# A change to a kernel

A Trainium2 kernel in raw Bass. Each change is traced through the code before it is run; then its result is given, and at the end why.

## The inputs

From the reference program:

~~~python
D_MODEL = 1024
BATCH = 1
SEQ = 512
DEPTH = 1
D_MIX = D_MODEL
D_ATTN = D_MIX // 2
D_LRU = D_MIX - D_ATTN
HEAD_DIM = 64
N_ATTN_HEADS = D_ATTN // HEAD_DIM
N_LRU_BLOCKS = 8
LRU_BLOCK = D_LRU // N_LRU_BLOCKS
CONV_WIDTH = 4
LRU_C = 8.0
Q_BLOCK = 128
N_GROUPS = 4
EXPERTS_PER_GROUP = 4
N_EXPERTS = N_GROUPS * EXPERTS_PER_GROUP
TOP_K_IN_GROUP = 2
D_EXPERT = D_MODEL // 2
LN_EPS = 1e-5
RMS_EPS = 1e-6
NEG_INF = -1e30
DEEPNORM_ALPHA = (2.0 * DEPTH) ** 0.25
DEEPNORM_BETA = (8.0 * DEPTH) ** -0.25
D_IN = 3 * D_ATTN + N_ATTN_HEADS + 2 * D_LRU
_first_inputs = first_inputs
_narrow_inputs = first_inputs
GRID_W = 64
CTX_LEN = 256
NA_HEADS = 8
NA_WIN_R = 8
NA_WIN_C = 16
GQA_HEADS = 8
GQA_KV_HEADS = 2
ROPE_THETA = 10000.0
N_EXPERTS_2 = 32
TOP_K = 4
D_FF = D_MODEL
SWIGLU_LIMIT = 7.0
SWIGLU_ALPHA = 1.702
EXPERT_BLOCK = 128
NORM_EPS = 1e-6
NA_WIDTH = NA_HEADS * HEAD_DIM
GQA_WIDTH = GQA_HEADS * HEAD_DIM
GQA_KV_WIDTH = GQA_KV_HEADS * HEAD_DIM
def setup_inputs(seed=0):
    out = dict(first_inputs(seed))
    for name, value in second_inputs(seed + 1).items():
        if name != "x":
            out[name + "_2"] = value
    return out
def setup_inputs(seed=0):
    import zlib
    import numpy as np
    out = dict(_drawn_inputs(seed))
    spreads = {}
    factors = {'ctx_2': 6.953,
     'c_ctx_2': 2.818,
     'b_mod_2': 8.0,
     'g_pre_mix_2': 8.0,
     'g_post_mix_2': 8.0,
     'g_pre_ffn_2': 8.0,
     'g_post_ffn_2': 28.038,
     'rpb_2': 51.382,
     'g_qnorm_2': 8.0,
     'g_knorm_2': 8.0,
     'b_router_2': 47.466,
     'b_gu_2': 43.319,
     'b_dn_2': 64.0}
    for name, (base, spread) in spreads.items():
        noise = np.random.default_rng([zlib.crc32(name.encode()), seed]).standard_normal(out[name].shape)
        drawn = base * np.exp(spread * noise) if base else spread * noise
        out[name] = __import__('jax').numpy.asarray(drawn.astype(out[name].dtype))
    for name, factor in factors.items():
        out[name] = (out[name] * factor).astype(out[name].dtype)
    return out
~~~

## The kernel

This version passes the check below. Parts that the changes do not touch are left out, as marked.

~~~python
from collections import namedtuple
from contextlib import ExitStack, contextmanager
import concourse.bass as bass
from concourse import mybir
F32 = mybir.dt.float32
F32R = mybir.dt.float32r
I32 = mybir.dt.int32
U32 = mybir.dt.uint32
ALU = mybir.AluOpType
ACT = mybir.ActivationFunctionType
AX = mybir.AxisListType
P = 128
D = 1024
KD = D // P
T = 512
TT = T // P
CTX = 256
TC = CTX // P
HD = 64
NH = 8
DA = 512
ALPHA = 2.0 ** 0.25
NEG = -1e30
SLOTS = 6
HI_SLOTS = 3
# ... lines 26 to 32 left out
def chain(eng, sem):
    count = [0]
    def link(ins):
        count[0] += 1
        ins.then_inc(sem, 1)
        eng.wait_ge(sem, count[0])
    return link
@contextmanager
def stage(nc):
    before = nc.snapshot_sems()
# ... lines 43 to 48 left out
def sems(nc, ctx, prefix, *names):
    return namedtuple("Semaphores", names)(*[nc.alloc_semaphore(name=f"{prefix}_{n}") for n in names])
def stream_sems(nc, ctx, prefix, used=None, after=None, offset=0):
    s = Parts()
    s.hi_made = nc.alloc_semaphore(name=f"{prefix}_hi_made")
    s.lo_made = nc.alloc_semaphore(name=f"{prefix}_lo_made")
    s.chunk_used = used if used is not None else nc.alloc_semaphore(name=(f"{prefix}_chunk_used"))
    s.after, s.offset = after, offset
    s.landed = [nc.alloc_semaphore(name=(f"{prefix}_landed{i}")) for i in range(SLOTS)]
    return s
def used_by(s, c, per=0, j=0):
    return s.after[c] if s.after is not None else per * j + (c + 1 + s.offset)
def load_chunk(sp, k, s, src, c, per=0, j=0):
    if per or c >= SLOTS:
        sp.wait_ge(s.chunk_used, used_by(s, c - SLOTS, per, j))
    dst = k.ring[:, c % SLOTS, :]
    if len(src.shape) == 3:
        dst = dst.rearrange("p (a b) -> p a b", a=src.shape[1])
    sp.dma_start(dst, src).then_inc(s.landed[c % SLOTS], 16)
def landed(eng, s, c, per=0, j=0):
    eng.wait_ge(s.landed[c % SLOTS], (per // SLOTS) * 16 * j + 16 * (c // SLOTS + 1))
def make_hi(act, k, s, c, per=0, j=0):
    landed(act, s, c, per, j)
    if per or c >= HI_SLOTS:
        act.wait_ge(s.chunk_used, used_by(s, c - HI_SLOTS, per, j))
    act.activation(k.hi_ring[:, c % HI_SLOTS, :], k.ring[:, c % SLOTS, :], ACT.Copy).then_inc(s.hi_made, 1)
def make_lo(dve, k, s, c, per=0, j=0):
    dve.wait_ge(s.hi_made, per * j + c + 1)
    raw = k.ring[:, c % SLOTS, :]
    dve.tensor_tensor(k.ring_lo[:, c % SLOTS, :], raw, k.hi_ring[:, c % HI_SLOTS, :].bitcast(F32),
                      ALU.subtract).then_inc(s.lo_made, 1)
def chunk_halves(pe, k, s, c, width, per=0, j=0):
    pe.wait_ge(s.lo_made, per * j + c + 1)
# ... lines 82 to 87 stand in the diff
            ("conv_b", a["conv_b"].rearrange("o (j p) -> (o j) p", p=P)),
            ("b_rg", a["b_rg"].rearrange("o (j p) -> (o j) p", p=P)),
            ("b_ig", a["b_ig"].rearrange("o (j p) -> (o j) p", p=P)),
# ... lines 91 to 98 left out
    at = 0
# ... lines 100 to 103 left out
def col(k, name, j=0, n=1):
    at = COLUMNS[name][0] + j
    return k.cols[:, at:at + n]
def setup(nc, k, a):
    rows, nrows = column_rows(a)
# ... lines 109 to 121 stand in the diff
        def _(pool):
            link = chain(pool, s.done)
            link(pool.memset(k.ident[:], 0.0))
            pool.affine_select(out=k.ident[:], in_=k.ident[:], compare_op=ALU.not_equal, fill=1.0, base=0,
# ... lines 126 to 139 left out
            link(pool.iota(k.half_row[0:32, :], pattern=[[0, 1]], base=0, channel_multiplier=1,
                      allow_small_or_imprecise_dtypes=True))
            link(pool.iota(k.half_row[32:64, :], pattern=[[0, 1]], base=0, channel_multiplier=1,
# ... lines 143 to 151 stand in the diff
            act.activation(k.silu[:], k.cols[:, COLUMNS["c1"][0]:COLUMNS["c1"][0] + 3 * KD],
                           ACT.Sigmoid).then_inc(s.sig, 1)
# ... lines 154 to 258 stand in the diff
        s = sems(nc, ctx, name, "rows", "chain", "ready", "root", "done", "stored")
        at = k.small
        stats = at[:, 0:ntt * halves * 6].rearrange("p (t h s) -> p t h s", t=ntt, s=6)
        aggr = at[:, 64:64 + 2 * ntt].rearrange("p (t s) -> p t s", s=2)
# ... lines 263 to 265 left out
        block = ctx.enter_context(nc.Block())
        @block.sync
        def _(sp):
            if gain is not None:
                sp.dma_start(gain_t, gain.partition_broadcast(P)).then_inc(s.rows, 16)
            if bias is not None:
                sp.dma_start(bias_t, bias.partition_broadcast(P)).then_inc(s.rows, 16)
            if store is not None:
                for t in range(ntt):
                    sp.wait_ge(s.done, t + 1)
                    sp.dma_start(store[t], dst[:, t, :]).then_inc(s.stored, 16)
                sp.wait_ge(s.stored, 16 * ntt)
# ... lines 278 to 311 left out
        def _(act):
            act.wait_ge(s.ready, 1)
            act.activation(rstd, inv, ACT.Sqrt).then_inc(s.root, 1)
def turn(nc, k, name, src, ntt, nk, scale, shift, hi, lo, plain=None):
    n = ntt * P
    with stage(nc) as ctx:
        s = sems(nc, ctx, name, "turned", "whole", "hi", "lo")
        whole = k.pair[:, :, 0:n]
        block = ctx.enter_context(nc.Block())
        @block.tensor
        def _(pe):
            for i in range(nk):
                if i >= 2:
                    pe.wait_ge(s.whole, i - 1)
                for t in range(ntt):
                    ins = pe.transpose(k.psum[:, i % 2, t * P:(t + 1) * P], src[:, t, i * P:(i + 1) * P], k.ident[:])
                ins.then_inc(s.turned, 1)
# ... lines 329 to 347 left out
        def _(dve):
            if plain is None:
                for i in range(nk):
                    dve.wait_ge(s.hi, i + 1)
                    dve.tensor_tensor(lo[:, i, :], whole[:, i % 2, :], hi[:, i, :].bitcast(F32),
                                      ALU.subtract).then_inc(s.lo, 1)
# ... lines 354 to 357 left out
        for use in ch["uses"]:
            count = use["tokens"] // P if use["kind"] == "T" else ch["width"] // P
            outs += [(n, use, i) for i in range(count)]
    after = [sum(o[0] <= n for o in outs) for n in range(len(chunks))]
# ... lines 362 to 364 left out
        stored = [nc.alloc_semaphore(name=f"{name}_stored{i}") for i in range(4)] if stores else []
        ss = stream_sems(nc, ctx, name, used=s.multiplied, after=after)
        block = ctx.enter_context(nc.Block())
        @block.sync
        def _(sp):
            for dst, src in loads:
                sp.dma_start(dst, src).then_inc(s.rows, 16)
            if rows is not None:
                sp.dma_start(rows[0], rows[1]).then_inc(s.rows, 16)
            for n, ch in enumerate(chunks):
                load_chunk(sp, k, ss, ch["src"], n)
# ... lines 376 to 456 left out
        block = ctx.enter_context(nc.Block())
        @block.sync
        def _(sp):
            sp.dma_start(w, a["w_in"][0, :, first:first + NH].rearrange("(k p) n -> p k n", p=P),
                         allow_slow_non_contiguous=True).then_inc(s.loaded, 16)
            sp.dma_start(b_f, a["b_f"].rearrange("o h -> h o")).then_inc(s.loaded, 16)
        @block.tensor
        def _(pe):
            pe.wait_ge(s.split, 2)
            for kk in range(KD):
                ins = split3(pe, k.psum[0:NH, 0, :], (w_hi[:, kk, :], w_lo[:, kk, :]),
                             [x[:, kk, :] for x in u], kk == 0, kk == KD - 1)
            ins.then_inc(s.multiplied, 1)
        @block.scalar
        def _(act):
            act.wait_ge(s.multiplied, 1)
            act.wait_ge(s.loaded, 32)
            act.activation(z, k.psum[0:NH, 0, :], ACT.Identity, bias=b_f).then_inc(s.biased, 1)
            act.wait_ge(s.biased, 1)
            act.wait_ge(s.biased, 2)
            act.activation(t1, t1, ACT.Exp, scale=-1.0).then_inc(s.exp, 1)
# ... lines 478 to 493 left out
def rg_lru(nc, k, a, xb, gb, xc, r, ig, gl, out):
    NJ = DA // P
    HW = HD
    with stage(nc) as ctx:
# ... lines 498 to 503 left out
        block = ctx.enter_context(nc.Block())
        @block.gpsimd
        def _(pool):
            pool.memset(xb[:, :, 0:3], 0.0)
            pool.memset(w_r, 0.0)
            pool.memset(w_i, 0.0).then_inc(s.zeroed, 1)
        @block.sync
        def _(sp):
            sp.wait_ge(s.zeroed, 1)
            for w, t in (("w_rg", w_r), ("w_ig", w_i)):
                for half in range(2):
                    rows = slice(half * HW, (half + 1) * HW)
                    for j in range(NJ):
                        sp.dma_start(t[rows, j, rows], a[w][0, 2 * j + half]).then_inc(s.loaded, 16)
# ... lines 518 to 563 left out
        def _(pe):
            pe.wait_ge(s.loaded, 16 * 4 * NJ)
            pe.wait_ge(s.conv, 1)
            for i, (w, j) in enumerate((w, j) for w in (w_r, w_i) for j in range(NJ)):
                pe.matmul(k.psum[:, i, :], w[:, j, :], xc[:, j, :], start=True, stop=True).then_inc(s.gates, 1)
        @block.scalar
        def _(act):
            act.wait_ge(s.lam, 1)
            act.activation(e, e, ACT.Exp, scale=-1.0).then_inc(s.lam_exp, 1)
            for i, (t, b, j) in enumerate((t, b, j) for t, b in ((r, "b_rg"), (ig, "b_ig")) for j in range(NJ)):
                act.wait_ge(s.gates, i + 1)
                act.activation(t[:, j, :], k.psum[:, i, :], ACT.Sigmoid, bias=col(k, b, j)).then_inc(s.gated, 1)
            act.wait_ge(s.cubic, 1)
            act.activation(flat(gl), flat(gl), ACT.Tanh, scale=0.7978845608028654).then_inc(s.tanh, 1)
# ... lines 578 to 580 left out
            for j in range(NJ):
                act.activation(xc[:, j, :], r[:, j, :], ACT.Tanh, scale=rate[:, j:j + 1]).then_inc(s.tanh_a, 1)
            act.wait_ge(s.tanh_a, NJ)
            for j in range(NJ):
# ... lines 585 to 591 stand in the diff
    with stage(nc) as ctx:
# ... lines 593 to 600 stand in the diff
                if u >= 2:
                    pe.wait_ge(s.exp_done, u - 1)
                for cols, lhs, rhs, start, stop in units[u]["products"]:
                    ins = pe.matmul(logits[:, u % 2, cols], lhs, rhs, start=start, stop=stop)
                ins.then_inc(s.scored, 1)
            def turn_probs(u):
                pe.wait_ge(s.exp_done, u + 1)
                for i, (g0, g1) in enumerate(groups[u]):
# ... lines 609 to 614 left out
                    ins.then_inc(s.turned, 1)
            def mix(u):
                pe.wait_ge(s.turned_read, upto[u])
                if u >= 2:
                    pe.wait_ge(s.put, u - 1)
# ... lines 620 to 622 left out
                                    start=g == 0, stop=g == blocks - 1)
                ins.then_inc(s.mixed, 1)
            score(0)
# ... lines 626 to 635 stand in the diff
            def find_max(u):
                dve.wait_ge(s.scored, u + 1)
                if units[u]["bias"] is not None:
                    bias = units[u]["bias"]
# ... lines 640 to 645 left out
            def put(u):
                dve.wait_ge(s.exp_done, u + 1)
                dve.reciprocal(inverse[:, u % 4:u % 4 + 1], total[:, u % 4:u % 4 + 1]).then_inc(s.inverted, 1)
                dve.wait_ge(s.mixed, u + 1)
                dve.wait_ge(s.inverted, u + 1)
                dve.tensor_scalar(units[u]["out"], k.psum[:, 6 + u % 2, 0:HD], inverse[:, u % 4:u % 4 + 1], None,
# ... lines 652 to 661 stand in the diff
                act.wait_ge(s.max_ready, u + 1)
                if u >= 2:
                    act.wait_ge(s.turned, upto[u - 2])
                if u >= 4:
                    act.wait_ge(s.put, u - 3)
                n = units[u]["n"]
                act.activation(probs[:, u % 2, 0:n], logits[:, u % 2, 0:n], ACT.Exp,
                               bias=neg_max[:, u % 2:u % 2 + 1],
                               accum_out=total[:, u % 4:u % 4 + 1]).then_inc(s.exp_done, 1)
            def read_turned(u):
                if u >= 2:
                    act.wait_ge(s.mixed, u - 1)
                for i, (g0, g1) in enumerate(groups[u]):
                    m = upto[u] - len(groups[u]) + i
                    act.wait_ge(s.turned, m + 1)
# ... lines 677 to 683 left out
def lru_norm(nc, k, lru, squares, hi, lo):
    NJ = DA // P
    with stage(nc) as ctx:
        s = sems(nc, ctx, "lrn", "squared", "summed", "chain", "mean", "root", "whole", "hi", "lo")
        rstd = k.pair[:, 0, :]
        block = ctx.enter_context(nc.Block())
        @block.vector
        def _(dve):
# ... lines 692 to 694 left out
            dve.wait_ge(s.summed, 1)
# ... lines 696 to 705 left out
        def _(pe):
            pe.wait_ge(s.squared, 1)
            for j in range(NJ):
                ins = pe.matmul(k.psum[:, 0, :], k.ones[:], squares[:, j, :], start=j == 0, stop=j == NJ - 1)
            ins.then_inc(s.summed, 1)
        @block.scalar
        def _(act):
            act.wait_ge(s.mean, 1)
            act.activation(rstd, rstd, ACT.Sqrt).then_inc(s.root, 1)
            for j in range(NJ):
# ... lines 716 to 725 stand in the diff
    xn = area(0, TT, D)
    u = (area(4096, KD, T, F32R), area(8192, KD, T, F32R))
# ... lines 728 to 732 left out
    def put_f(dst, j0, offset=0, scale=1.0):
        def put(act, link, psum, i):
            return act.activation(dst[:, j0 + i, offset:offset + T], psum, ACT.Copy, scale=scale)
        return put
    def put_t(dst, c0):
        def put(act, link, psum, i):
            return act.activation(dst[:, i, c0:c0 + 256], psum[:, 0:256], ACT.Copy)
# ... lines 740 to 743 left out
    for first, kind, put in ((gate0, "F", lambda h: put_f(xb, 2 * h, 3)), (gate0 + DA, "F", lambda h: put_f(gb, 2 * h)),
                             (0, "F", lambda h: put_f(q, 2 * h, scale=HD ** -0.5)), (DA, "F", lambda h: put_f(kf, 2 * h)),
                             (2 * DA, "T", lambda h: put_t(v, 256 * h))):
# ... lines 747 to 753 left out
    probs, turned, o = area(0, 2, T), area(1024, 2, T), area(2048, TT, DA)
    units = []
    for h in range(NH):
        rows, j = slice(HD * (h % 2), HD * (h % 2) + HD), h // 2
        for t in range(TT):
            n = (t + 1) * P
            units.append(dict(
                products=[(slice(0, n), q[rows, j, t * P:n], kf[rows, j, 0:n], True, False),
                          (slice(0, n), k.neg_sel[:, h, :], cum[:, 0:n], False, False),
# ... lines 763 to 769 stand in the diff
    turn(nc, k, "t1a", on, TT, 4, col(k, "g_attn", 0, 4), None, mixed[0][:, 0:4, :], mixed[1][:, 0:4, :])
    lru_norm(nc, k, lru, area(4096, 4, T), mixed[0][:, 4:8, :], mixed[1][:, 4:8, :])
    out_projection(nc, k, "out1", a["w_out"][0], mixed, k.gate_rows[0:1, :], k.arena[:, 0:D])
    normalise(nc, k, "n1b", k.x, TT, D, k.x, True, 1e-5, gain=a["ln1_g"][0], bias=a["ln1_b"][0])
def out_projection(nc, k, name, w, mixed, gate_dram, gate):
    def put(h):
        cols = slice(256 * h, 256 * (h + 1))
        def step(dve, link, psum, i):
            tmp = quarter(k, i)
            link(dve.tensor_tensor(tmp, psum[:, 0:256], gate[:, cols], ALU.mult))
            return dve.scalar_tensor_tensor(out=k.x[:, i, cols], in0=k.x[:, i, cols], scalar=ALPHA,
                                            in1=tmp, op0=ALU.mult, op1=ALU.add)
        return step
# ... lines 783 to 790 left out
def route(nc, k, name, u, routers, experts, top, groups):
    E, G = experts, groups
    W = E + G
    R = k.route
    NI = R.max_items + 1
    with stage(nc) as ctx:
        s = sems(nc, ctx, name, "loaded", "scored", "chain", "gexp_in", "gexp", "wexp_in", "wexp", "chosen",
                 "ranked", "slots", "listed")
        at = [0]
# ... lines 800 to 810 left out
        w, bias, logits = take(KD, W), take(W), take(TT, W)
# ... lines 812 to 822 left out
        block = ctx.enter_context(nc.Block())
        @block.sync
        def _(sp):
            c = 0
            for ws, bs in routers:
                n = ws.shape[1]
                sp.dma_start(w[:, :, c:c + n], ws.rearrange("(k p) n -> p k n", p=P),
                             allow_slow_non_contiguous=True).then_inc(s.loaded, 16)
                sp.dma_start(bias[:, c:c + n], bs.partition_broadcast(P)).then_inc(s.loaded, 16)
                c += n
# ... lines 833 to 854 left out
        def _(act):
            if G:
                act.wait_ge(s.gexp_in, 1)
                act.activation(g_shift, g_shift, ACT.Exp).then_inc(s.gexp, 1)
            act.wait_ge(s.wexp_in, 1)
            act.activation(shifted, shifted, ACT.Exp).then_inc(s.wexp, 1)
# ... lines 861 to 961 left out
    def area(first, n, cols, dtype=F32):
# ... lines 963 to 968 left out
    gate, line, sig, prod = (k.arena[:, 7168 + 512 * i:7680 + 512 * i] for i in range(4))
# ... lines 970 to 982 left out
        ss = stream_sems(nc, ctx, name, offset=SLOTS)
        block = ctx.enter_context(nc.Block())
# ... lines 985 to 1306 left out
def combine(nc, k, name, top, y, gate_dram=None):
# ... lines 1308 to 1311 left out
    gate = k.rows[:, 0, :]
    with stage(nc) as ctx:
        s = sems(nc, ctx, name, "rows", "added", "chain")
        landed_y = [nc.alloc_semaphore(name=(f"{name}_y{i}")) for i in range(NB)]
        block = ctx.enter_context(nc.Block())
        @block.sync
        def _(sp):
            if gate_dram is not None:
                sp.dma_start(gate, gate_dram[0].partition_broadcast(P)).then_inc(s.rows, 16)
# ... lines 1321 to 1326 left out
        def _(dve):
# ... lines 1328 to 1330 left out
            for t in range(TT):
# ... lines 1332 to 1340 left out
                        dve.tensor_scalar(total[:, t, :], got[:, m % NB, :], wt, None, ALU.mult).then_inc(s.added, 1)
                if gate_dram is not None:
                    dve.wait_ge(s.added, (t + 1) * top)
# ... lines 1344 to 1358 stand in the diff
                        second=[(1, a["w_e_up"][0], 0, 0)], down=a["w_e_down"][0], bias=None, down_bias=None, swiglu=False,
                        scale=k.mod["sc2"], shift=k.mod["sh2"], x=k.xn_dram, y=k.y_dram)
    experts(nc, k, "e1", m)
    combine(nc, k, "c1", 2, k.y_dram, k.gate_rows[1:2, :])
    normalise(nc, k, "n1c", k.x, TT, D, k.x, True, 1e-5, gain=a["ln2_g"][0], bias=a["ln2_b"][0])
GRID_W = 64
GRID_H = T // GRID_W
WIN_R, WIN_C = 8, 16
RPB_R, RPB_C = 2 * WIN_R - 1, 2 * WIN_C - 1
RPB_PAD = 64
RPB_SIZE = NH * RPB_R * RPB_C + 2 * RPB_PAD
NDR = 14
KV = 128
# ... lines 1372 to 1378 left out
def load_tiles(nc, k, name, loads):
    with stage(nc) as ctx:
        s = sems(nc, ctx, name, "loaded")
        block = ctx.enter_context(nc.Block())
        @block.sync
        def _(sp):
            for dst, src in loads:
                sp.dma_start(dst, src).then_inc(s.loaded, 16)
            sp.wait_ge(s.loaded, 16 * len(loads))
# ... lines 1388 to 1390 left out
        s = sems(nc, ctx, name, "loaded", "chain", "mean", "root")
# ... lines 1392 to 1396 left out
        block = ctx.enter_context(nc.Block())
        @block.sync
        def _(sp):
            sp.dma_start(g, gain.partition_broadcast(P)).then_inc(s.loaded, 16)
        @block.scalar
        def _(act):
            act.wait_ge(s.mean, 1)
            act.activation(rstd, mean, ACT.Sqrt).then_inc(s.root, 1)
# ... lines 1405 to 1435 left out
def neighbour_bias(nc, k, a, table, mask):
    size = NH * RPB_R * RPB_C
    zeros = k.small[0:1, 0:RPB_PAD]
    with stage(nc) as ctx:
# ... lines 1440 to 1442 left out
        block = ctx.enter_context(nc.Block())
# ... lines 1444 to 1464 left out
        def _(sp):
# ... lines 1466 to 1471 left out
            for half in range(2):
                for h in range(NH):
                    first = RPB_PAD + (h * RPB_R + 1 - half) * RPB_C + WIN_C - 1 - (GRID_W - 1)
                    src = bass.AP(k.rpb_pad.tensor, first, [[1, GRID_W], [RPB_C, NDR], [1, GRID_W]])
# ... lines 1476 to 1495 left out
def add_gated(nc, k, name, y, gate_dram):
    gate = k.rows[:, 0, :]
    with stage(nc) as ctx:
        s = sems(nc, ctx, name, "loaded", "scaled")
        block = ctx.enter_context(nc.Block())
        @block.sync
        def _(sp):
            sp.dma_start(gate, gate_dram[0].partition_broadcast(P)).then_inc(s.loaded, 16)
        @block.vector
        def _(dve):
            dve.wait_ge(s.loaded, 16)
            for t in range(TT):
                dve.tensor_tensor(y[:, t, :], y[:, t, :], gate, ALU.mult).then_inc(s.scaled, 1)
            for t in range(TT):
# ... lines 1510 to 1528 stand in the diff
    normalise(nc, k, "n2c", ctx_x, TC, D, ctx_n, False, 1e-6)
    turn(nc, k, "t2c", ctx_n, TC, KD, k.mod["scc"], k.mod["shc"], *uc)
    KEYS = T + CTX
    ka, va, kvb = area(16384, 4, KEYS), area(19456, TT + TC, DA), area(22528, TT + TC, 2 * KV)
    qa, qb = area(0, 4, T), area(2048, TT, DA)
    def use_f(dst, j0, first, uu, tokens, scale=1.0):
        return dict(kind="F", u=uu, tokens=tokens, put=lambda act, link, psum, i: act.activation(
            dst[:, j0 + i, first:first + tokens], psum[:, 0:tokens], ACT.Copy, scale=scale))
    def use_t(dst, t0, c0, uu, tokens):
        return dict(kind="T", u=uu, tokens=tokens, put=lambda act, link, psum, i: act.activation(
            dst[:, t0 + i, c0:c0 + 256], psum[:, 0:256], ACT.Copy))
    staged = [0]
    def use_gate(branch, c0):
        def put(act, link, psum, i):
            staged[0] += 1
            return act.activation(quarter(k, staged[0] - 1), psum[:, 0:256], ACT.Sigmoid)
        return dict(kind="T", u=u, tokens=T, put=put,
                    store=lambda i: k.branch_gates[branch, i * P:(i + 1) * P, c0:c0 + 256])
    w = a["w_in_2"][0]
    at, chunks = 0, []
# ... lines 1549 to 1585 left out
    probs = k.rows[:, :, 0:KEYS]
    turned = k.arena[:, 2048:2048 + 2 * KEYS].rearrange("p (b g n) -> p b g n", b=2, n=P)
    units = []
    for h in range(NH):
        rows, j = slice(HD * (h % 2), HD * (h % 2) + HD), h // 2
# ... lines 1591 to 1599 left out
    units = []
    for h in range(NH):
        kv = h // 4
        rows = slice(HD * kv, HD * kv + HD)
        for t in range(TT):
            q = qbt[rows, h % 4, t * P:(t + 1) * P]
            units.append(dict(
                products=[(slice(0, T), q, kbt[rows, 0, 0:T], True, True),
                          (slice(T, KEYS), q, kbt[rows, 0, T:KEYS], True, True)],
                bias=None, n=KEYS, v=[kvb[:, g, KV + HD * kv:KV + HD * kv + HD] for g in range(TT + TC)],
# ... lines 1610 to 1616 left out
    gates = [area(4096, TT, D), area(8192, TT, D)]
    def put_z(branch, c0):
        def put(dve, link, psum, i):
            out = z[:, i, c0:c0 + 512]
            if branch == 0:
                return dve.tensor_tensor(out, psum, gates[0][:, i, c0:c0 + 512], ALU.mult)
            tmp = k.pair[:, i % 2, :]
            link(dve.tensor_tensor(tmp, psum, gates[1][:, i, c0:c0 + 512], ALU.mult))
            return dve.tensor_tensor(out, out, tmp, ALU.add)
# ... lines 1626 to 1637 left out
def copy_tiles(nc, k, name, dst, src):
    with stage(nc) as ctx:
        block = ctx.enter_context(nc.Block())
        @block.vector
# ... lines 1642 to 1655 stand in the diff
    normalise(nc, k, "n2f", f, TT, D, f, False, 1e-6, gain=a["g_post_ffn_2"][0])
    add_gated(nc, k, "ag3", f, k.gate_rows[3:4, :])
def program(nc, a, out, stop=None, start=None):
    with ExitStack() as ctx:
        def sb(name, shape, dtype=F32):
            return ctx.enter_context(nc.sbuf_tensor("sb_" + name, shape, dtype))
        k = Parts()
        def sb_twice(name, shape):
            at = -(-nc.sbuf_base // 32) * 32
            return sb(name, shape), nc.alloc_sbuf_tensor_at(f"sb_{name}_r", shape, F32R, offset=at)
        k.ring, k.ring_lo = sb_twice("ring", [P, SLOTS, CHUNK])
        k.hi_ring = sb("hi_ring", [P, HI_SLOTS, CHUNK], F32R)
        k.x = sb("x", [P, TT, D])
        k.ident, k.ones, k.before, k.causal = (sb(n, [P, P]) for n in ("ident", "ones", "before", "causal"))
        k.neg_sel = sb("neg_sel", [NH, NH, P])
        k.iota, k.token, k.half_row = sb("iota", [P, P]), sb("token", [P, TT]), sb("half_row", [64, 1])
        k.rows = sb("rows", [P, 2, D])
        k.pair = sb("pair", [P, 2, 512])
# ... lines 1674 to 1682 stand in the diff
        k.route.expert_i, k.route.expert_f = sb("expert_i", [P, 48], I32), sb("expert_f", [P, 48])
        k.route.ids, k.route.dest = sb("ids", [P, 48], I32), sb("dest", [P, 48], I32)
        k.route.last, k.route.weight = sb("last", [P, 1], I32), sb("weight", [P, TT, 4])
        k.branch_gates = nc.dram_tensor("branch_gates", (2, T, D), F32).ap()
# ... lines 1687 to 1693 stand in the diff
            if start is not None:
                start = None if stage_name == start else start
                continue
# ... lines 1697 to 1700 left out
def finish(nc, k, out):
    with stage(nc) as ctx:
        stored = nc.alloc_semaphore(name="stored")
        block = ctx.enter_context(nc.Block())
        @block.sync
        def _(sp):
            sp.dma_start(out.rearrange("o (t p) d -> p (o t) d", p=P), k.x[:]).then_inc(stored, 16)
            sp.wait_ge(stored, 16)
# ... lines 1709 to 1713 left out
def kernel(**inputs):
# ... lines 1715 to 1720 left out
    for name, value in values.items():
        value = _np.ascontiguousarray(value)
        arrays[f"in_{name}_dram"] = value
        aps[name] = nc.dram_tensor(f"in_{name}_dram", value.shape, mybir.dt.from_np(value.dtype),
                                   kind="ExternalInput").ap()
# ... lines 1726 to 1729 left out
~~~

## The check

Each version is built for the chip and then run in the instruction-level simulator with its race detector on. The run must end, and the outputs must be finite and agree with the reference within bounds. A version can fail by a data race, a semaphore race, a deadlock, NaN or inf, wrong values, a read of memory that it has not written, or a refusal by the build. The simulator fills memory that was never written with NaN and refuses most reads of bytes that still belong to an earlier tile.

## Change 1, to the kernel above

~~~diff
--- before.py
+++ after.py
@@ -82,6 +82,7 @@
     hi = k.hi_ring[:, c % HI_SLOTS, :].rearrange("p (a b) -> p a b", b=width)
     lo = k.ring_lo[:, c % SLOTS, :].rearrange("p (a b) -> p a b", b=width)
     return hi, lo
+NBIAS = 6 * KD
 COLUMNS = {}
 def column_rows(a):
     rows = [("conv_w", a["conv_w"].rearrange("o w (j p) -> (o w j) p", p=P)),
@@ -109,13 +110,17 @@
     with stage(nc) as ctx:
         s = sems(nc, ctx, "set", "loaded", "x_loaded", "made", "turned", "copied", "sig", "done", "silu")
         row_tile = k.arena[0:nrows, 0:P]
-        turned = k.psum[:, 0, 0:nrows]
+        bias_tile = k.arena[0:2 * NBIAS, P:2 * P]
+        turned, bias_turned = k.psum[:, 0, 0:nrows], k.psum[:, 1, 0:2 * NBIAS]
         block = ctx.enter_context(nc.Block())
         @block.sync
         def _(sp):
             for name, ap in rows:
                 at, n = COLUMNS[name]
                 sp.dma_start(row_tile[at:at + n, :], ap).then_inc(s.loaded, 16)
+            for i, b in enumerate(("b_ada", "b_mod_2")):
+                sp.dma_start(bias_tile[i * NBIAS:(i + 1) * NBIAS, :],
+                             a[b].rearrange("o (j p) -> (o j) p", p=P)).then_inc(s.loaded, 16)
             sp.dma_start(k.x[:], a["x"].rearrange("o (t p) d -> p (o t) d", p=P)).then_inc(s.x_loaded, 16)
             sp.wait_ge(s.x_loaded, 16)
         @block.gpsimd
@@ -143,9 +148,10 @@
                       allow_small_or_imprecise_dtypes=True))
         @block.tensor
         def _(pe):
-            pe.wait_ge(s.loaded, 16 * len(rows))
+            pe.wait_ge(s.loaded, 16 * (len(rows) + 2))
             pe.wait_ge(s.made, 1)
-            pe.transpose(turned, row_tile, k.ident[0:nrows, 0:nrows]).then_inc(s.turned, 1)
+            pe.transpose(turned, row_tile, k.ident[0:nrows, 0:nrows])
+            pe.transpose(bias_turned, bias_tile, k.ident[0:2 * NBIAS, 0:2 * NBIAS]).then_inc(s.turned, 1)
         @block.scalar
         def _(act):
             act.wait_ge(s.copied, 1)
@@ -154,105 +160,110 @@
         @block.vector
         def _(dve):
             dve.wait_ge(s.turned, 1)
+            dve.tensor_copy(k.bias_cols[:], bias_turned)
             dve.tensor_copy(k.cols[:], turned).then_inc(s.copied, 1)
             dve.wait_ge(s.copied, 1)
             dve.wait_ge(s.sig, 1)
             dve.tensor_tensor(k.silu[:], k.silu[:], k.cols[:, COLUMNS["c1"][0]:COLUMNS["c1"][0] + 3 * KD],
                               ALU.mult).then_inc(s.silu, 1)
-def modulation(nc, k, name, w, b, jobs):
-    pieces = sorted({job[0] for job in jobs})
-    NQ = 4
+NQ = 4
+NACC = 4
+class Modulation:
+    def __init__(self, nc, ctx, name, jobs, acc, psum, turns=1):
+        self.jobs, self.acc, self.psum, self.turns = jobs, acc, psum, turns
+        self.s = sems(nc, ctx, name, "used", "acc", "summed", "put", "stored", "chain")
+        self.landed = [nc.alloc_semaphore(name=f"{name}_landed{i}") for i in range(SLOTS)]
+        self.pieces = []
+        for i, job in enumerate(jobs):
+            if not self.pieces or self.pieces[-1][0] != job[1:3]:
+                self.pieces.append((job[1:3], job[0], []))
+            self.pieces[-1][2].append(i)
+        self.steps = [(n, q, kk, i) for n, (_, _, group) in enumerate(self.pieces) for q in range(NQ)
+                      for kk in range(2) for i in group]
+        self.per = -(-len(self.steps) // turns)
+        self.rows = sum(job[7] is not None for job in jobs)
+    def ready(self, u):
+        return [i for n, q, kk, i in self.steps[max(u, 0) * self.per:max(u + 1, 0) * self.per] if q == NQ - 1 and kk == 1]
+    def load(self, k, sp):
+        for n, ((_, piece), w, _) in enumerate(self.pieces):
+            for q in range(NQ):
+                c = n * NQ + q
+                if c >= SLOTS:
+                    sp.wait_ge(self.s.used, c - SLOTS + 1)
+                src = w[0, q * 256:(q + 1) * 256, piece * D:(piece + 1) * D]
+                sp.dma_start(k.ring[:, c % SLOTS, :].rearrange("p (k n) -> p k n", k=2),
+                             src.rearrange("(k p) n -> p k n", p=P)).then_inc(self.landed[c % SLOTS], 16)
+    def accumulate(self, k, dve, u):
+        for n, q, kk, i in self.steps[u * self.per:(u + 1) * self.per]:
+            c, group, acc = n * NQ + q, self.pieces[n][2], self.acc[i % NACC]
+            dve.wait_ge(self.landed[c % SLOTS], 16 * (c // SLOTS + 1))
+            chunk = k.ring[:, c % SLOTS, :].rearrange("p (k n) -> p k n", k=2)[:, kk, :]
+            cond = self.jobs[i][3]
+            scale = k.silu[:, KD * cond + 2 * q + kk:KD * cond + 2 * q + kk + 1]
+            if q == kk == 0:
+                if i >= NACC:
+                    dve.wait_ge(self.s.summed, i - NACC + 1)
+                ins = dve.tensor_scalar(acc, chunk, scale, None, ALU.mult)
+            else:
+                dve.wait_ge(self.s.acc, self.done(n, q, kk, i))
+                ins = dve.scalar_tensor_tensor(out=acc, in0=chunk, scalar=scale, in1=acc, op0=ALU.mult, op1=ALU.add)
+            ins.then_inc(self.s.acc, 1)
+            if kk == 1 and i == group[-1]:
+                dve.wait_ge(self.s.acc, self.steps.index((n, q, kk, i)) + 1)
+                dve.sem_inc(self.s.used, 1)
+    def done(self, n, q, kk, i):
+        return self.steps.index((n, q, 0, i) if kk else (n, q - 1, 1, i)) + 1
+    def sum(self, k, pe, jobs):
+        for i in jobs:
+            n = [n for n, p in enumerate(self.pieces) if i in p[2]][0]
+            pe.wait_ge(self.s.acc, self.steps.index((n, NQ - 1, 1, i)) + 1)
+            if i >= 2:
+                pe.wait_ge(self.s.put, i - 1)
+            for kd in range(KD):
+                ins = pe.matmul(self.psum[i % 2][:, kd:kd + 1], self.acc[i % NACC][:, kd * P:(kd + 1) * P],
+                                k.ones[:, 0:1], start=True, stop=True)
+            ins.then_inc(self.s.summed, 1)
+    def put(self, k, dve, jobs):
+        for i in jobs:
+            _, block, piece, _, kind, target, gain, _ = self.jobs[i]
+            at = block * NBIAS + piece * KD
+            bias, psum = k.bias_cols[:, at:at + KD], self.psum[i % 2]
+            dve.wait_ge(self.s.summed, i + 1)
+            if kind == "plain":
+                dve.tensor_tensor(target, psum, bias, ALU.add).then_inc(self.s.put, 1)
+                continue
+            ins = dve.scalar_tensor_tensor(out=target, in0=psum, scalar=1.0, in1=bias, op0=ALU.add, op1=ALU.add)
+            if kind == "gain":
+                ins.then_inc(self.s.chain, 1)
+                dve.wait_ge(self.s.chain, sum(job[4] == "gain" for job in self.jobs[:i + 1]))
+                ins = dve.tensor_tensor(target, target, gain, ALU.mult)
+            ins.then_inc(self.s.put, 1)
+    def store(self, pool):
+        for i, job in enumerate(self.jobs):
+            if job[7] is not None:
+                pool.wait_ge(self.s.put, i + 1)
+                pool.dma_start(job[7].rearrange("o (k p) -> p (o k)", p=P), job[5],
+                               allow_slow_non_contiguous=True).then_inc(self.s.stored, 16)
+        if self.rows:
+            pool.wait_ge(self.s.stored, 16 * self.rows)
+def modulation(nc, k, name, jobs):
     with stage(nc) as ctx:
-        s = sems(nc, ctx, name, "bias", "acc", "summed", "put", "row", "chain")
-        ss = stream_sems(nc, ctx, name)
-        acc = k.arena[:, 0:2 * D].rearrange("p (a n) -> p a n", a=2)
-        bias_row = k.arena[0:1, 2 * D:2 * D + 6 * D]
-        gate_row = k.arena[0:1, 8 * D:9 * D]
+        m = Modulation(nc, ctx, name, jobs, [k.arena[:, D * i:D * (i + 1)] for i in range(NACC)],
+                       [k.psum[:, b, 0:KD] for b in range(2)])
         block = ctx.enter_context(nc.Block())
-        by_piece = [[(i, job) for i, job in enumerate(jobs) if job[0] == piece] for piece in pieces]
         @block.sync
         def _(sp):
-            sp.dma_start(bias_row, b).then_inc(s.bias, 16)
-            for n, (piece, q) in enumerate((piece, q) for piece in pieces for q in range(NQ)):
-                src = w[0, q * 256:(q + 1) * 256, piece * D:(piece + 1) * D]
-                load_chunk(sp, k, ss, src.rearrange("(k p) n -> p k n", p=P), n)
+            m.load(k, sp)
         @block.vector
         def _(dve):
-            link = chain(dve, s.chain)
-            for n, group in enumerate(by_piece):
-                for q in range(NQ):
-                    c = n * NQ + q
-                    landed(dve, ss, c)
-                    chunk = k.ring[:, c % SLOTS, :].rearrange("p (k n) -> p k n", k=2)
-                    for kk in range(2):
-                        for i, job in group:
-                            scale = k.silu[:, KD * job[1] + 2 * q + kk:KD * job[1] + 2 * q + kk + 1]
-                            if q == kk == 0:
-                                if i >= 2:
-                                    dve.wait_ge(s.summed, i - 1)
-                                ins = dve.tensor_scalar(acc[:, i % 2, :], chunk[:, kk, :], scale, None, ALU.mult)
-                            else:
-                                ins = dve.scalar_tensor_tensor(out=acc[:, i % 2, :], in0=chunk[:, kk, :],
-                                                               scalar=scale, in1=acc[:, i % 2, :],
-                                                               op0=ALU.mult, op1=ALU.add)
-                            if q == NQ - 1 and kk == 1:
-                                ins.then_inc(s.acc, 1)
-                            else:
-                                link(ins)
-                    if q < NQ - 1:
-                        dve.sem_inc(ss.chunk_used, 1)
-                for i, job in group:
-                    dve.wait_ge(s.acc, i + 1)
-                dve.sem_inc(ss.chunk_used, 1)
-                for i, (_, cond, kind, target, gain) in group:
-                    dve.wait_ge(s.summed, i + 1)
-                    if kind == "shift":
-                        dve.tensor_copy(target, k.psum[:, i % 2, 0:KD]).then_inc(s.put, 1)
-                    elif kind == "scale":
-                        if gain is None:
-                            dve.tensor_scalar(target, k.psum[:, i % 2, 0:KD], 1.0, None, ALU.add).then_inc(s.put, 1)
-                        else:
-                            dve.scalar_tensor_tensor(out=target, in0=k.psum[:, i % 2, 0:KD], scalar=1.0,
-                                                     in1=gain, op0=ALU.add, op1=ALU.mult).then_inc(s.put, 1)
-                    else:
-                        gates = sum(1 for _, job in enumerate(jobs[:i]) if job[2] == "gate")
-                        if gates:
-                            dve.wait_ge(s.row, 16 * gates)
-                        dve.tensor_scalar(gate_row.rearrange("p (a n) -> p a n", a=2), k.psum[0:1, 2:4, :],
-                                          1.0 if gain else 0.0, None, ALU.add).then_inc(s.put, 1)
+            m.accumulate(k, dve, 0)
+            m.put(k, dve, range(len(jobs)))
         @block.tensor
         def _(pe):
-            pe.wait_ge(s.bias, 16)
-            for i, (piece, cond, kind, target, gain) in enumerate(jobs):
-                pe.wait_ge(s.acc, i + 1)
-                if i >= 1:
-                    pe.wait_ge(s.put, i)
-                if kind == "gate":
-                    for h in range(2):
-                        cols = slice(h * 512, (h + 1) * 512)
-                        pe.matmul(k.psum[0:1, 2 + h, :], k.ones[:, 0:1], acc[:, i % 2, cols], start=True, stop=False)
-                        last = pe.matmul(k.psum[0:1, 2 + h, :], k.ones[0:1, 0:1],
-                                         bias_row[:, piece * D + h * 512:piece * D + (h + 1) * 512],
-                                         start=False, stop=True)
-                else:
-                    for kd in range(KD):
-                        cols = slice(kd * P, (kd + 1) * P)
-                        pe.matmul(k.psum[:, i % 2, kd:kd + 1], acc[:, i % 2, cols], k.ones[:, 0:1],
-                                  start=True, stop=False)
-                        last = pe.matmul(k.psum[:, i % 2, kd:kd + 1],
-                                         bias_row[:, piece * D + kd * P:piece * D + (kd + 1) * P],
-                                         k.ones[0:1, 0:1], start=False, stop=True)
-                last.then_inc(s.summed, 1)
+            m.sum(k, pe, range(len(jobs)))
         @block.gpsimd
         def _(pool):
-            rows = 0
-            for i, (_, cond, kind, target, gain) in enumerate(jobs):
-                if kind == "gate":
-                    pool.wait_ge(s.put, i + 1)
-                    pool.dma_start(target, gate_row).then_inc(s.row, 16)
-                    rows += 1
-            if rows:
-                pool.wait_ge(s.row, 16 * rows)
+            m.store(pool)
 def normalise(nc, k, name, src, ntt, width, dst, centre, eps, gain=None, bias=None, store=None):
     halves = width // 512
     with stage(nc) as ctx:
@@ -585,7 +596,7 @@
                 act.activation(r[:, j, :], r[:, j, :], ACT.Exp, scale=rate[:, j:j + 1]).then_inc(s.tanh_a, 1)
             act.wait_ge(s.variance, 1)
             act.activation(flat(xc), flat(gb), ACT.Sqrt).then_inc(s.root, 1)
-def attention(nc, k, name, units, probs, turned, put_scale=1.0):
+def attention(nc, k, name, units, probs, turned, beside=None):
     groups = [[(g, min(g + 4, u["n"] // P)) for g in range(0, u["n"] // P, 4)] for u in units]
     upto = [sum(len(g) for g in groups[:i + 1]) for i in range(len(units))]
     logits = k.psum[:, 0:4, :].rearrange("p (b a) n -> p b (a n)", b=2)
@@ -593,8 +604,16 @@
         s = sems(nc, ctx, name, "scored", "chain", "max_ready", "exp_done", "turned", "turned_read", "mixed",
                  "inverted", "put")
         neg_max, total, inverse = k.small[:, 0:2], k.small[:, 8:12], k.small[:, 16:20]
+        last = len(units) - 1
+        m = beside(nc, ctx, len(units)) if beside is not None else None
         block = ctx.enter_context(nc.Block())
-        last = len(units) - 1
+        if m is not None:
+            @block.sync
+            def _(sp):
+                m.load(k, sp)
+            @block.gpsimd
+            def _(pool):
+                m.store(pool)
         @block.tensor
         def _(pe):
             def score(u):
@@ -626,10 +645,15 @@
             for u in range(len(units)):
                 if u < last:
                     score(u + 1)
+                if m is not None:
+                    m.sum(k, pe, m.ready(u - 2))
                 if u >= 1:
                     mix(u - 1)
                 turn_probs(u)
             mix(last)
+            if m is not None:
+                for u in (last - 1, last):
+                    m.sum(k, pe, m.ready(u))
         @block.vector
         def _(dve):
             link = chain(dve, s.chain)
@@ -652,10 +676,16 @@
                                   ALU.mult).then_inc(s.put, 1)
             for u in range(len(units)):
                 find_max(u)
+                if m is not None:
+                    m.put(k, dve, m.ready(u - 3))
+                    m.accumulate(k, dve, u)
                 if u >= 2:
                     put(u - 2)
             for u in range(max(0, last - 1), last + 1):
                 put(u)
+            if m is not None:
+                for u in (last - 2, last - 1, last):
+                    m.put(k, dve, m.ready(u))
         @block.scalar
         def _(act):
             def exp(u):
@@ -716,10 +746,26 @@
                 act.wait_ge(s.whole, j + 1)
                 act.activation(hi[:, j, :], lru[:, j, :], ACT.Copy).then_inc(s.hi, 1)
 def block_one_mixer(nc, k, a):
-    modulation(nc, k, "mod1", a["w_ada"], a["b_ada"],
-               [(0, 0, "shift", k.mod["sh1"], None), (1, 0, "scale", k.mod["sc1"], None),
-                (2, 0, "gate", k.gate_rows[0:1, :], True), (3, 0, "shift", k.mod["sh2"], None),
-                (4, 0, "scale", k.mod["sc2"], None), (5, 0, "gate", k.gate_rows[1:2, :], True)])
+    w_1, w_2 = a["w_ada"], a["w_mod_2"]
+    g_mix, g_ffn = col(k, "g_mix", 0, KD), col(k, "g_ffn", 0, KD)
+    mod, gate = k.mod, k.gate_rows
+    modulation(nc, k, "mod1", [(w_1, 0, 0, 0, "plain", mod["sh1"], None, None),
+                               (w_1, 0, 1, 0, "plus one", mod["sc1"], None, None)])
+    later = [(w_1, 0, 2, 0, "plus one", mod["gt1"], None, gate[0:1, :]),
+             (w_1, 0, 3, 0, "plain", mod["sh2"], None, gate[4:5, :]),
+             (w_1, 0, 4, 0, "plus one", mod["sc2"], None, gate[5:6, :]),
+             (w_1, 0, 5, 0, "plus one", mod["gt2"], None, gate[1:2, :]),
+             (w_2, 1, 0, 1, "plain", mod["sh1_2"], None, None),
+             (w_2, 1, 0, 2, "plain", mod["shc"], None, None),
+             (w_2, 1, 1, 1, "gain", mod["sc1_2"], g_mix, None),
+             (w_2, 1, 1, 2, "gain", mod["scc"], g_mix, None),
+             (w_2, 1, 2, 1, "plain", mod["gt1_2"], None, gate[2:3, :]),
+             (w_2, 1, 3, 1, "plain", mod["sh2_2"], None, gate[6:7, :]),
+             (w_2, 1, 4, 1, "gain", mod["sc2_2"], g_ffn, gate[7:8, :]),
+             (w_2, 1, 5, 1, "plain", mod["gt2_2"], None, gate[3:4, :])]
+    def beside(nc, ctx, turns):
+        return Modulation(nc, ctx, "mod2", later, [k.arena[:, 4096 + D * i:4096 + D * (i + 1)] for i in range(NACC)],
+                          [k.psum[:, b, 0:KD] for b in (1, 3)], turns)
     def area(first, n, cols, dtype=F32):
         t = (k.arena if dtype is F32 else k.arena_r)[:, first:first + n * cols]
         return t.rearrange("p (a b) -> p a b", a=n)
@@ -763,7 +809,7 @@
                           (slice(n - P, n), k.ident[:], k.causal[:], False, True)],
                 bias=None, n=n, v=[v[:, g, h * HD:(h + 1) * HD] for g in range(t + 1)],
                 out=o[:, t, h * HD:(h + 1) * HD]))
-    attention(nc, k, "at1", units, probs, turned.rearrange("p b (g n) -> p b g n", n=P))
+    attention(nc, k, "at1", units, probs, turned.rearrange("p b (g n) -> p b g n", n=P), beside)
     mixed = (area(12288, KD, T, F32R), area(16384, KD, T, F32R))
     on = area(4096, TT, DA)
     normalise(nc, k, "n1a", o, TT, DA, on, False, 1e-6)
@@ -1344,15 +1390,15 @@
                     link(dve.tensor_tensor(total[:, t, :], total[:, t, :], gate, ALU.mult))
                     dve.scalar_tensor_tensor(out=k.x[:, t, :], in0=k.x[:, t, :], scalar=ALPHA, in1=total[:, t, :],
                                              op0=ALU.mult, op1=ALU.add)
-def moe_inputs(nc, k, name, centre, eps):
+def moe_inputs(nc, k, name, centre, eps, scale, shift):
     xn = k.arena[:, 0:TT * D].rearrange("p (t d) -> p t d", t=TT)
     u = k.arena[:, TT * D:2 * TT * D].rearrange("p (k n) -> p k n", k=KD)
     normalise(nc, k, name + "n", k.x, TT, D, xn, centre, eps,
               store=[k.xn_dram[t * P:(t + 1) * P, :] for t in range(TT)])
-    turn(nc, k, name + "t", xn, TT, KD, k.mod["sc2"], k.mod["sh2"], None, None, plain=u)
+    turn(nc, k, name + "t", xn, TT, KD, scale, shift, None, None, plain=u)
     return u
 def block_one_moe(nc, k, a):
-    u = moe_inputs(nc, k, "m1", True, 1e-5)
+    u = moe_inputs(nc, k, "m1", True, 1e-5, k.mod["sc2"], k.mod["sh2"])
     k.route.max_items = 23
     route(nc, k, "r1", u, [(a["w_grp"][0], a["b_grp"][0]), (a["w_exp"][0], a["b_exp"][0])], 16, 2, 4)
     m = Experts(width=512, experts=16, first=[(0, a["w_e_gate"][0], 0, 0)],
@@ -1510,19 +1556,13 @@
                 dve.wait_ge(s.scaled, t + 1)
                 dve.tensor_tensor(k.x[:, t, :], k.x[:, t, :], y[:, t, :], ALU.add)
 def block_two_mixer(nc, k, a):
-    g_mix, g_ffn = col(k, "g_mix", 0, KD), col(k, "g_ffn", 0, KD)
-    modulation(nc, k, "mod2", a["w_mod_2"], a["b_mod_2"],
-               [(0, 1, "shift", k.mod["sh1"], None), (0, 2, "shift", k.mod["shc"], None),
-                (1, 1, "scale", k.mod["sc1"], g_mix), (1, 2, "scale", k.mod["scc"], g_mix),
-                (2, 1, "gate", k.gate_rows[2:3, :], False), (3, 1, "shift", k.mod["sh2"], None),
-                (4, 1, "scale", k.mod["sc2"], g_ffn), (5, 1, "gate", k.gate_rows[3:4, :], False)])
     def area(first, n, cols, dtype=F32):
         t = (k.arena if dtype is F32 else k.arena_r)[:, first:first + n * cols]
         return t.rearrange("p (a b) -> p a b", a=n)
     xn = area(0, TT, D)
     u = (area(4096, KD, T, F32R), area(8192, KD, T, F32R))
     normalise(nc, k, "n2", k.x, TT, D, xn, False, 1e-6)
-    turn(nc, k, "t2", xn, TT, KD, k.mod["sc1"], k.mod["sh1"], *u)
+    turn(nc, k, "t2", xn, TT, KD, k.mod["sc1_2"], k.mod["sh1_2"], *u)
     ctx_x, ctx_n = area(0, TC, D), area(2048, TC, D)
     uc = (area(12288, KD, CTX, F32R), area(14336, KD, CTX, F32R))
     load_tiles(nc, k, "ctx", [(ctx_x, a["ctx_2"].rearrange("o (t p) d -> p (o t) d", p=P))])
@@ -1642,14 +1682,14 @@
         def _(dve):
             dve.tensor_copy(dst, src)
 def block_two_moe(nc, k, a):
-    u = moe_inputs(nc, k, "m2", False, 1e-6)
+    u = moe_inputs(nc, k, "m2", False, 1e-6, k.mod["sc2_2"], k.mod["sh2_2"])
     k.route.max_items = 47
     route(nc, k, "r2", u, [(a["w_router_2"][0], a["b_router_2"][0])], 32, 4, 0)
     w_gu = a["w_gu_2"][0]
     m = Experts(width=1024, experts=32, first=[(0, w_gu, 0, 0), (1, w_gu, 1024, 1024)],
                         second=[(2, w_gu, 512, 512), (3, w_gu, 1536, 1536)], down=a["w_dn_2"][0],
                         bias=[a["b_gu_2"][0], a["b_dn_2"][0]], down_bias=2048, swiglu=True,
-                        scale=k.mod["sc2"], shift=k.mod["sh2"], x=k.xn_dram, y=k.y_dram)
+                        scale=k.mod["sc2_2"], shift=k.mod["sh2_2"], x=k.xn_dram, y=k.y_dram)
     experts(nc, k, "e2", m)
     combine(nc, k, "c2", 4, k.y_dram)
     f = k.arena[:, 0:TT * D].rearrange("p (t d) -> p t d", t=TT)
@@ -1674,9 +1714,12 @@
         k.small = sb("small", [P, 128])
         k.small_hi, k.small_lo = (sb(n, [P, KD, NH], F32R) for n in ("small_hi", "small_lo"))
         k.cols = sb("cols", [P, column_rows(a)[1]])
+        k.bias_cols = sb("bias_cols", [P, 2 * NBIAS])
         k.silu = sb("silu", [P, 3 * KD])
-        mods = sb("mods", [P, 6, KD])
-        k.mod = {n: mods[:, i, :] for i, n in enumerate(("sh1", "sc1", "sh2", "sc2", "shc", "scc"))}
+        names = ("sh1", "sc1", "gt1", "sh2", "sc2", "gt2", "shc", "scc", "sh1_2", "sc1_2", "gt1_2", "sh2_2", "sc2_2",
+                 "gt2_2")
+        mods = sb("mods", [P, len(names), KD])
+        k.mod = {n: mods[:, i, :] for i, n in enumerate(names)}
         k.arena, k.arena_r = sb_twice("arena", [P, ARENA])
         k.psum = ctx.enter_context(nc.psum_tensor("psum_all", [P, 8, 512], F32))
         k.route = Parts()
@@ -1687,7 +1730,7 @@
         k.rpb_pad = nc.dram_tensor("rpb_pad", (RPB_SIZE,), F32).ap()
         k.xn_dram = nc.dram_tensor("xn_dram", (T, D), F32).ap()
         k.y_dram = nc.dram_tensor("y_dram", (4 * T + P, D), F32).ap()
-        k.gate_rows = nc.dram_tensor("gate_rows", (4, D), F32).ap()
+        k.gate_rows = nc.dram_tensor("gate_rows", (8, D), F32).ap()
         setup(nc, k, a)
         for stage_name, run in (("mix1", block_one_mixer), ("moe1", block_one_moe), ("mix2", block_two_mixer),
                                 ("full", block_two_moe)):
~~~

### Trace

1. Hunks in order.
- `NBIAS = 48`.
- `setup`: two more DMAs into `arena[0:96,128:256]`, a second transpose into bank 1, a copy into `bias_cols`, and a `loaded` count raised by 32.
- `modulation` becomes class `Modulation`: semaphores `used, acc, summed, put, stored, chain`, six `landed`, four accumulators, two PSUM slices, work cut into turns.
- `attention`: `put_scale` goes, `beside` comes; SP and Pool get bodies, and PE and DVE get `sum`, `put`, `accumulate`.
- `block_one_mixer`: `mod1` has 2 jobs; `mod2` has 12 jobs beside `at1`, with accumulators in arena 4096..8191 and banks 1 and 3.
- `moe_inputs` takes scale and shift; block two reads the `_2` names.
- `program`: `bias_cols`, 14 mods, `gate_rows` of 8 rows.

2. Setup. Is the second bias DMA counted, and are the shapes legal? Bias rows are 6144/128 = 48 each, so 96 partitions. `bias_tile` is [96,128], the identity slice is 96x96, and the output is [128,96] in bank 1. PE waits for `16 * (len(rows) + 2)`, exactly the DMAs on `loaded`. Only the second transpose increments `turned`; PE matmuls complete in program order, so 1 covers both. Row tile columns 0..127 and bias columns 128..255 are disjoint. `bias_cols` is next read in another stage, and its copy precedes the `copied` increment on the in-order VectorE.

3. Bias index. `at = block * NBIAS + piece * KD`: block 1, piece 5 gives 88..95, inside 96. Column kd holds elements piece*1024 + kd*128 + p, the same layout as `psum[:, kd]` from `acc[:, kd*P:(kd+1)*P]`. Values: "plain" is psum+b, "plus one" is psum+1+b, "gain" is (psum+1+b)*gain. The removed branches gave the same, with the first block's gates adding 1 and the second's adding 0. Each add or multiply reads at most one PSUM tensor.

4. Pieces and steps. `job[1:3]` is (block, piece). The later list gives ten pieces, groups [0],[1],[2],[3],[4,5],[6,7],[8],[9],[10],[11]. Steps are 8*12 = 96, turns 32, `per` = 3. Last steps fall at 7, 15, 23, 31, 46, 47, 62, 63, 71, 79, 87, 95, that is turns 2, 5, 7, 10, 15, 15, 20, 21, 23, 26, 29, 31. For `mod1`: 16 steps, one turn. No step is lost, as 32*3 = 96.

5. Accumulator read after write. Job 0, step 1 waits `acc >= 1`; step 2 (q=1, kk=0) uses `(n, q-1, 1, i)`, index 1, so it waits 2. In the pair group, step 34 is (4,0,1,4) and waits for step 32's completion, 33. Each update increments `acc` once in order on the same engine. Every in-place reread is therefore behind a semaphore, one of the cures that the Trainium skill's VectorE page names, since DRAIN is no fence.

6. Ring. Chunk 0 goes to slot 0. Chunk 6 waits `used >= 1`, incremented after `acc` reaches the last group member's kk=1 step. Chunk 39 is slot 3 and waits `used >= 34`; its reader waits landed 16*7 = 112, the seventh load of that slot (3, 9, ..., 39). One DMA per slot is in flight, so 16s cannot mix. In the pair group both readers precede `group[-1]`'s kk=1 step.

7. Reuse of accumulators and banks. Job 4's first write waits `summed >= 1`, job 11's waits 8: the reader of `acc[i % 4]` is done. PE's job 2 waits `put >= 1` before rewriting bank 1, and job 11 waits 10. `sum` increments `summed` on its eighth matmul, which completes last. Each column matmul has `start=True, stop=True`, so clearing the bank's bits leaves the other columns' data intact.

8. Do banks 1 and 3 collide with logits? `p (b a) n -> p b (a n)` with b=2 gives banks 0-1 and 2-3. In `at1`, `n = (t + 1) * P` is at most 512, so only banks 0 and 2 are touched. The mix output is in 6 and 7. The bank line of the turned probabilities is left out. The j=0 put reads bank 1 while PE may write bank 3 or bank 0: different banks.

9. Can the three engines wait in a ring? PE trip r runs score(r+1), sum(ready(r-2)), mix(r-1), turn_probs(r). DVE trip r runs find_max(r), put(ready(r-3)), accumulate(r), put(r-2).
- DVE trip r needs score(r), mix(r-2) and sums of turn r-3, all from PE trip r-1 or before.
- PE trip r needs find_max(r) of DVE trip r, by way of `exp_done`, and `acc` of DVE trip r-2 and earlier puts. Job 2 at PE trip 9 needs put of job 0, at DVE trip 5. Jobs 4 and 5 at PE 17 need jobs 2 and 3, put at 10 and 13. Job 6 at 22 needs job 4, put at 18; job 8 at 25 needs job 6, put at 23. Job 11 after the loop needs job 9, put at 29.
- Accumulate on DVE: job 7 starts at turn 16 and needs job 3, summed at PE 12. Job 8 at turn 21 needs job 4, summed at 17. Job 11 at turn 29 needs job 7, summed at 23.
No cycle appears.

10. Ends. PE's loop sums turns up to 29, then 30 and 31. DVE's loop puts turns up to 28, then 29, 30, 31; jobs 10 and 11 are among them. `ready(-3)` slices 0:0. `mod1` calls with turns=1: accumulate(0), then both jobs.

11. Gain chain. Jobs 6, 7, 10 are "gain" and wait `chain` 1, 2, 3. The semaphore belongs to prefix `mod2`, apart from attention's `link`. Gains come from `cols`, filled in setup.

12. Stores. Pool waits `put >= i + 1`, then writes [128,8] to a row viewed as `p (o k)`: element k*128+p, matching the mod layout. Eight jobs have rows, so the wait is 128. Readers of rows 0-3 come in later stages and find the old meaning. Each DMA has 1024 four-byte runs, slow but allowed by the flag.

13. New names. `sh1`/`sc1` come from `mod1`; `sc2`/`sh2` are written beside `at1`, before moe1; `_2` names have separate columns, so moe1 still reads block one's values. `shc`/`scc` are written once and read in block two.

14. Arena 4096..8191 during `at1`. `probs`, `turned`, `o` end at 4096. `u` occupied 4096..12287 and is finished with after the projections. `on` and `squares` take 4096..6143 right after attention, so nothing read after attention was there; the places of `cum`, `q`, `kf`, `v`, and for 6144..8191 that of `lru`, stand in left-out lines. The projection outputs must avoid `u` while it is read, but `lru` could be in either half. That stays unseen. The ring has no other user in `at1`.

15. Space. Growth is 384 + 256 = 640 bytes per partition; `ARENA` is left out, so no total can be formed.

16. Weighing. No printed line yields a fault. The riskiest new access is PE writing banks 1 and 3 beside the logits, closed by `n = (t + 1) * P` with `t < TT`; next is arena 4096..8191, on lines not printed. The forecast is that the version will pass.

Verdict before the run: it passes the check (chance of passing: 82 in 100).

### Result

The version passed the check.

## Why change 1 passed

A near version failed with a data race:

~~~text
PsumBankConflict: PSUM bank conflict (core 0): DVE READ(psum_all) and the earlier PE WRITE(psum_all) both use PSUM bank 6, partitions 0-31, and nothing orders them: the earlier instruction is PE instruction #700 and engine DVE is only synchronized with PE instructions through #685.
Prior Instruction I-1688 :  PE Matmult out=[dt.float32@psum_all_set+3335:[[4096, 128], [1, 1]]] in=[dt.float32@sb_ones_set:[[128, 128], [1, 1]], dt.float32@sb_arena_set+4992:[[24700, 128], [1, 128]]] start_tensor_calc=True stop_tensor_calc=True tile_size=(128, 128) tile_position=(0, 0)  update:S[mod2_summed]++1
[cut]
~~~

From that version to this one:

~~~diff
--- before.py
+++ after.py
@@ -766,5 +766,5 @@
     def beside(nc, ctx, turns):
         return Modulation(nc, ctx, "mod2", later, [k.arena[:, 4096 + D * i:4096 + D * (i + 1)] for i in range(NACC)],
-                          [k.psum[:, b, 256:256 + KD] for b in (6, 7)], turns)
+                          [k.psum[:, b, 0:KD] for b in (1, 3)], turns)
     def area(first, n, cols, dtype=F32):
         t = (k.arena if dtype is F32 else k.arena_r)[:, first:first + n * cols]
~~~

The place most likely to break is the PSUM home of the twelve `mod2` jobs. They run beside `at1`, where PE and DVE already work in other banks. `[k.psum[:, b, 0:KD] for b in (1, 3)]` keeps them apart. `logits` spans banks 0 to 3, but `n = (t + 1) * P` is at most 512, so units touch only banks 0 and 2. Banks 1 and 3 are then read only by `put` of `Modulation`, after `summed >= i + 1`, and rewritten only after `put >= i - 1`.

The near version used `256:256 + KD` in banks 6 and 7. The message's offset 3335 is 6*512 + 263: bank 6, the eighth column. Its input offset 4992 is 4096 + 896, the last slice of accumulator 0. The DVE reader is likely attention's `k.psum[:, 6 + u % 2, 0:HD]`. That read waits for `mixed >= u + 1`, and no wait holds the `m.sum` of the next PE trip behind it. On PE trip 4, job 0 may write bank 6 while DVE runs `put(2)`. Columns 0 to 63 and 256 to 263 are disjoint, yet the message counts the bank and partitions. The PSUM page gives the same rule, bank by quadrant, and reports a hardware error on trn2.

The trace in hindsight. The forecast was right. Step 8 decided it, with step 7 for the reuse of each bank: banks 1 and 3 lie outside what `at1` writes. Recounted: 96 steps in 32 turns of 3, last steps at turns 2, 5, 7, 10, 15, 15, 20, 21, 23, 26, 29 and 31, chunk 39 at `used >= 34` and landed 112, eight stores for 128, growth of 640 bytes. Steps 8, 14 and 15 left points on lines not printed: the bank of the turned probabilities, the contents of arena 4096 to 8191, and the space total. The run settles all three for the checker.

To carry over. When work is moved beside a running PE and DVE pipeline, list every bank that the pipeline's engines touch with the real tile sizes, and give the added work banks outside that list. Disjoint columns inside a shared bank are not enough.
